# A change to a kernel

A Trainium2 kernel in raw Bass. Each change is traced through the code before it is run; then its result is given, and at the end why.

## The inputs

From the reference program:

~~~python
D_MODEL = 1024
BATCH = 1
SEQ = 512
DEPTH = 2
N_HEADS = 16
N_KV_HEADS = 2
HEAD_DIM = 64
GROUP = N_HEADS // N_KV_HEADS
ROT_DIM = HEAD_DIM // 4
ROPE_THETA = 500000.0
WINDOW = 128
BLOCK = 128
CONV_CH = D_MODEL // 2
CONV_WIDTH = 31
D_FF = -(-(8 * D_MODEL) // (3 * 256)) * 256
EPS = 1e-6
Q_W = N_HEADS * HEAD_DIM
KV_W = N_KV_HEADS * HEAD_DIM
IN_W = Q_W + 2 * KV_W + 2 * CONV_CH + 2 * D_MODEL
SPLITS = tuple(int(s) for s in np.cumsum([Q_W, KV_W, KV_W, CONV_CH, CONV_CH, D_MODEL])[:])
DEPTH_2 = 1
EXPAND = 2
D_MIX = EXPAND * D_MODEL
D_SSD = D_MIX // 2
D_SB = D_MIX - D_SSD
N_SSD_HEADS = D_SSD // HEAD_DIM
N_SB_HEADS = D_SB // HEAD_DIM
SSD_GROUPS = 2
SSD_STATE = 128
CONV_WIDTH_2 = 4
D_CONV = D_SSD + 2 * SSD_GROUPS * SSD_STATE
SSD_CHUNK = 128
SB_BLOCK = 128
D_FF_2 = -(-8 * D_MODEL // (3 * 256)) * 256
N_MOD = 6
IN_SPLITS = [int(s) for s in np.cumsum([D_SSD, D_CONV, N_SSD_HEADS, D_SB, D_SB])]
D_IN_PROJ = IN_SPLITS[-1] + D_SB
def setup_inputs(seed=0):
    out = dict(first_inputs(seed))
    for name, value in second_inputs(seed + 1).items():
        if name != "x":
            out[name + "_2"] = value
    return out
def setup_inputs(seed=0):
    import zlib
    import numpy as np
    out = dict(_drawn_inputs(seed))
    spreads = {}
    factors = {'norm_mix': 4.391,
     'q_norm': 8.0,
     'k_norm': 8.0,
     'sinks': 8.0,
     'conv_b': 2.93,
     'conv_ln_g': 5.027,
     'conv_ln_b': 5.571,
     'norm_ffn': 2.827,
     'b_ada_2': 5.878,
     'norm1_w_2': 8.0,
     'conv_b_2': 64.0,
     'd_skip_2': 200.0,
     'ssd_norm_w_2': 173.07,
     'q_norm_w_2': 80.627,
     'k_norm_w_2': 86.918,
     'norm2_w_2': 22.727}
    for name, (base, spread) in spreads.items():
        noise = np.random.default_rng([zlib.crc32(name.encode()), seed]).standard_normal(out[name].shape)
        drawn = base * np.exp(spread * noise) if base else spread * noise
        out[name] = __import__('jax').numpy.asarray(drawn.astype(out[name].dtype))
    for name, factor in factors.items():
        out[name] = (out[name] * factor).astype(out[name].dtype)
    return out
~~~

## The kernel

This version passes the check below. Parts that the changes do not touch are left out, as marked.

~~~python
import concourse.bass as bass
from concourse import mybir
from contextlib import ExitStack
F32, F32R, BF16, I32 = mybir.dt.float32, mybir.dt.float32r, mybir.dt.bfloat16, mybir.dt.int32
ACT, ALU = mybir.ActivationFunctionType, mybir.AluOpType
AX = mybir.AxisListType
P, T, D = 128, 512, 1024
KT = D // P
BLK = T // P
DEPTH = 2
HD, NH = 64, 16
FT = 22
# ... lines 13 to 22 left out
    at, out = 0, {}
# ... lines 24 to 27 left out
LAYER_PARAMS, LAYER_COLS = columns([("norm_mix", KT), ("norm_ffn", KT), ("qk_gain", 9), ("sink", NH),
# ... lines 29 to 34 left out
CONSTS, N_CONSTS = columns([("ident", P), ("ones", P), ("halves", 64), ("later", P), ("keep", P), ("swap", P),
                            ("cos", T), ("sin", T)])
def build(nc, x_t, stream, ada, params, consts, masks, spreads, out_t):
    ctx = ExitStack()
    with ctx:
# ... lines 40 to 50 left out
        tmp = sb("tmp", [P, 6, T])
# ... lines 52 to 55 left out
        rstd_q, rstd_k = root[0:NH, :], rstd[0:NH, :]
# ... lines 57 to 61 left out
        neg_sink = sb("neg_sink", [P, NH])
# ... lines 63 to 66 left out
        with ExitStack() as region:
# ... lines 68 to 72 left out
            v_t, v = sb("v_t", [P, T], F32, region), sb("v", [P, BLK, P], F32, region)
            glu = sb("glu", [P, CT, T + TAPS - 1], F32, region)
            conv = sb("conv", [P, CT, T], F32, region)
            q_floor, k_root, k_rstd = (sb(n, [P, w], F32, region) for n, w in (("q_floor", BLK), ("k_root", 2 * BLK), ("k_rstd", 2 * BLK)))
            q_root, q_scale, q_minus = (sb(n, [P, BLK * NH], F32, region) for n in ("q_root", "q_scale", "q_minus"))
# ... lines 78 to 86 left out
        with ExitStack() as region:
            xc = sb("xc", [P, XT, T], F32, region)
            xg = sb("xg", [P, BLK, D], F32, region)
# ... lines 90 to 92 left out
            with ExitStack() as before_heads:
                bn = sb("bn", [P, 2, BLK, P], F32, before_heads)
# ... lines 95 to 97 left out
                to_end, whole = sb("to_end", [P, BLK, NH], F32, before_heads), sb("whole", [P, BLK, NH], F32, before_heads)
            sb("under_v2", [P, BLK, D], F32, region)
            acs_t = sb("acs_t", [P, T], F32, region)
            dt_acs = sb("dt_acs", [P, 2, BLK, NH], F32, region)
        with ExitStack() as region:
            sh_ = sb("ssd_h", [P, KT, T], F32R, region)
            with ExitStack() as early:
                spread2 = sb("spread2", [NH, 8, P], F32, early)
            sp1 = sb("sp1", [P, 2048], F32, region)
            sl_ = sb("ssd_l", [P, KT, T], F32R, region)
            q2, k2 = sb("q2", [P, KT, T], F32, region), sb("k2", [P, KT, T], F32, region)
            v2 = sb("v2", [P, BLK, D], F32, region)
            ls1 = sb("ls1", [P, 1280], F32, region)
# ... lines 111 to 122 stand in the diff
        hi_ready, lo_ready = stage("hi_ready"), stage("lo_ready")
        used = stage("used")
        eps_ready = stage("eps_ready")
        consts_ready = stage("consts_ready")
        sq_ready, sq_used = stage("sq_ready"), stage("sq_used")
        root_ready, rstd_ready = stage("root_ready"), stage("rstd_ready")
        hh_ready, hl_ready = stage("hh_ready"), stage("hl_ready")
        x_new = stage("x_new")
        lin_free = stage("lin_free")
# ... lines 132 to 154 left out
        logit_ready, abs_ready, log_exp, log1p_ready, soft_ready, cum_ready, weight_ready, o_ready, oh_ready, ol_ready = (
            stage(n) for n in ("logit_ready", "abs_ready", "log_exp", "log1p_ready", "soft_ready", "cum_ready", "weight_ready", "o_ready", "oh_ready", "ol_ready"))
# ... lines 157 to 164 left out
        suffix_ready = stage("suffix_ready")
# ... lines 166 to 178 left out
        minus_later, keep = cst_of("later"), cst_of("keep")
        minus_ones = swap
# ... lines 181 to 193 left out
        SSD_FIRST, SSD_STEP = 2, 6
        TAPS_U, TAPS_Q = [0, 0, 4, 5, 5, 5], [5, 3, 3, 6, 6, 6, 6, 6]
        LN_TMP = [0, 1, 4, 5]
        PAIRS = NH // 2
        def ssd_tile_after(t, i):
            n = SSD_FIRST * KT + SSD_STEP * t + i + 1
            return n // KT - 1 if n % KT == 0 else None
        v_tmp = [root, rstd]
        within = [[tmp[:, 2, :], tmp[:, 3, :]], [cos, sin]]
# ... lines 203 to 208 left out
        def _(sp):
            sp.dma_start(par[:, :], params).then_inc(params_in, 16)
            sp.dma_start(raw[:, 0, :], stream[0]).then_inc(raw_in[0], 16)
            first = CONSTS["keep"][0]
            sp.dma_start(cst[:, 0:first], consts[:, 0:first]).then_inc(consts_in, 16)
            sp.dma_start(raw[:, 1, :], stream[1]).then_inc(raw_in[1], 16)
            sp.dma_start(cst[:, first:], consts[:, first:]).then_inc(tables_in, 16)
# ... lines 216 to 229 left out
        def _(pool):
# ... lines 231 to 246 left out
            def tap(l, j):
# ... lines 248 to 255 left out
                if j == TAPS - 1:
                    pool.wait_ge(pool_linked, added)
                    nc.gpsimd.tensor_scalar(acc, acc, 0.5, par_l(l, "conv_b"), ALU.mult, ALU.add).then_inc(pool_conv, 1)
# ... lines 259 to 274 left out
        def _(act):
            links = [0]
            def link(instruction):
                links[0] += 1
                instruction.then_inc(act_linked, 1)
                act.wait_ge(act_linked, links[0])
# ... lines 281 to 291 left out
            def square(item, src):
                if item >= 2:
                    act.wait_ge(sq_used, item - 1)
                af(tmp[:, item % 2, :], src, ACT.Square).then_inc(sq_ready, 1)
            def root_of(item, dst, src, mean):
                act.wait_ge(sq_used, item)
                af(dst, src, ACT.Sqrt, bias=eps[0:src.shape[0], :], scale=mean).then_inc(root_ready, 1)
            def root_of_sum(n):
                act.wait_ge(sum_ready, n)
                if n <= N1:
                    af(root[:, :], bank[:, 4, :], ACT.Sqrt, bias=eps[:, :], scale=1.0 / D).then_inc(root_ready, 1)
                else:
                    af(rms[:, :], bank[:, 4, 0:BLK], ACT.Sqrt, bias=eps[:, :], scale=1.0 / D).then_inc(root_ready, 1)
# ... lines 305 to 310 left out
            for l in range(DEPTH):
                c0, m0, s0 = l * C_LAYER, l * M_LAYER, l * SQ_LAYER
                for t in range(KT):
# ... lines 314 to 318 left out
                    af(hh[:, t, :], x[:, t, :], ACT.Copy, scale=par_l(l, "norm_mix", t)).then_inc(hh_ready, 1)
# ... lines 320 to 322 left out
                for t in range(CT):
                    round_chunk(c0 + C_U + 2 * t + RW)
                    act.wait_ge(lin_free, m0 + M_U + 2 * t + 1)
                    af(tmp[:, 2 + t % 2, :], tmp[:, 2 + t % 2, :], ACT.Tanh, scale=0.5).then_inc(half_tanh, 1)
# ... lines 327 to 343 left out
                def gate(g):
# ... lines 345 to 347 left out
                    af(th[:, 1 - g // 8, g % 8, :], tmp[:, 2 + g % 2, :], ACT.Tanh, scale=0.5).then_inc(gate_tanh, 1)
# ... lines 349 to 351 left out
                def exps(g):
# ... lines 353 to 358 left out
                    for i in range(4):
                        kv, at = i // 2, n * NH + 2 * (2 * j + i % 2) + i // 2
                        af(prob[:, g % 2, i, lo:], bank[:, b + kv, (i % 2) * 2 * P + lo:(i % 2 + 1) * 2 * P], ACT.Exp,
                           bias=neg_max[:, g % 2, i:i + 1], scale=q_scale[:, at:at + 1], accum_out=den[:, g % 2, i:i + 1])
                    act.wait_ge(max_ready, 2 * (16 * l + g) + 2)
                    af(sink_exp[:, g % 2, :], sink_arg[:, g % 2, :], ACT.Exp).then_inc(exp_ready, 1)
                def merged_hi(m):
                    act.wait_ge(merged, KT * l + m + 1)
                    af(mh[:, m, :], tmp[:, 4 + m % 2, :], ACT.Copy, scale=0.5).then_inc(mh_ready, 1)
# ... lines 368 to 371 left out
                for g in range(16):
# ... lines 373 to 388 left out
                    if g == 11:
                        for t in range(CT):
                            act.wait_ge(conv_normed, CT * l + t + 1)
                            af(conv[:, t, :], conv[:, t, :], ACT.Silu, bias=par_l(l, "ln_b", t), scale=par_l(l, "ln_g", t)).then_inc(silu_ready, 1)
# ... lines 393 to 409 left out
                for t in range(KT):
# ... lines 411 to 414 left out
                    af(hh[:, t, :], x[:, t, :], ACT.Copy, scale=par_l(l, "norm_ffn", t)).then_inc(hh_ready, 1)
                root_of_sum(2 * l + 2)
                cg, mg, pg = c0 + C_GU, l * M_LAYER + M_GU, l * FT
                with act.Fori(0, FT // 2) as i:
                    for p in range(2):
# ... lines 420 to 424 left out
                        af(ah[:, bass.ts(i * 2 + p, T)], tmp[:, 4 + p, :], ACT.Copy).then_inc(ah_ready, 1)
# ... lines 426 to 438 left out
            def scaled_tiles(nu, shift):
                n = nu - N1
                def scale(t):
# ... lines 442 to 444 left out
                    af(tmp[:, 4 + t % 2, :], tmp[:, 2 + t % 2, :], ACT.Identity,
                       bias=mod[:, shift + t:shift + t + 1], scale=mod_gain[:, n, t:t + 1]).then_inc(scaled, 1)
# ... lines 447 to 452 left out
            link(af(touched[:, :], eps[:, :], ACT.Sqrt))
# ... lines 454 to 459 left out
            af(neg_a[:, :], par_m("a_log"), ACT.Exp).then_inc(neg_a_ready, 1)
            for i in range(XT):
# ... lines 462 to 464 left out
                af(xc[:, i, :], xc[:, i, :], ACT.Silu, bias=par_m("conv_b", i)).then_inc(xc_ready, 1)
            round_chunk(CB + B_DT + RW)
            act.wait_ge(lin_free, MB + M_DT + 1)
            link(af(acs_t[:, :], dt_t[:, :], ACT.Abs))
            link(af(acs_t[:, :], acs_t[:, :], ACT.Exp, scale=-1.0))
            af(acs_t[:, :], acs_t[:, :], ACT.Ln, bias=1.0).then_inc(dt_log, 1)
            for t in range(KT):
                act.wait_ge(used, CB + B_Z + t + 1)
                round_chunk(CB + B_Z + t + RW)
                if t == 3:
                    act.wait_ge(end_ready, 1)
                    af(whole[:, :, :].rearrange("p a b -> p (a b)"), bank[:, 5, 0:BLK * NH], ACT.Exp)
                    act.wait_ge(end_diff, 1)
                    af(to_end[:, :, :], to_end[:, :, :], ACT.Exp).then_inc(end_exp, 1)
# ... lines 479 to 490 left out
            def put_v(t):
                act.wait_ge(v2_turned, t + 1)
                af(v2[:, :, t * P:t * P + P], bank[:, 7, :].rearrange("p (a b) -> p a b", a=BLK), ACT.Copy).then_inc(v2_out, 1)
            for t in range(KT):
                for e in range(2):
                    act.wait_ge(run_diff, 2 * t + e + 1)
                    af(within[t % 2][e], within[t % 2][e], ACT.Exp).then_inc(diff_exp, 1)
# ... lines 498 to 500 left out
                for e in range(2):
                    af(across[e], bank[:, e, :], ACT.Exp).then_inc(run_exp, 1)
# ... lines 503 to 515 left out
            act.dma_start(spread2[:, :, :], spreads[0:NH, 0:8, :]).then_inc(spread2_in, 16)
# ... lines 517 to 519 left out
            for i in range(16):
# ... lines 521 to 523 left out
                square(SB + S_HEADS + i, q2[:, i, :] if i < 8 else k2[:, i - 8, :])
                if i == 8:
                    root_of(SB + S_HEADS + 8, rstd_q, bank[0:NH, 6, :], 1.0 / HD)
            root_of(SB + S_HEADS + 16, rstd_k, bank[0:NH, 7, :], 1.0 / HD)
            for t in range(SSD_FIRST):
                act.wait_ge(used, CB + B_WO + t + 1)
                round_chunk(CB + B_WO + t + RW)
            def heads_out(t):
                act.wait_ge(o_ready, t + 1)
# ... lines 533 to 548 stand in the diff
                        act.wait_ge(used, CB + B_WO + m + 1)
                        round_chunk(CB + B_WO + m + RW)
            heads_out(PAIRS - 1)
            link(af(touched[:, :], eps[:, :], ACT.Sqrt))
            for t in range(KT):
                act.wait_ge(used, CB + B_WO + KT + t + 1)
                round_chunk(CB + B_WO + KT + t + RW)
                act.wait_ge(x_new, XN + t + 1)
                square(SB + S_NORM2 + t, x[:, t, :])
# ... lines 558 to 560 left out
            with act.Fori(0, FT // 2) as i:
                for p in range(2):
# ... lines 563 to 567 left out
                    af(ah[:, bass.ts(i * 2 + p, T)], tmp[:, 4 + p, :], ACT.Copy).then_inc(ah_ready, 1)
# ... lines 569 to 573 left out
        def _(dve):
            links = [0]
            tt, ts, stt = nc.vector.tensor_tensor, nc.vector.tensor_scalar, nc.vector.scalar_tensor_tensor
            roots = [0]
            def link(instruction):
                links[0] += 1
                instruction.then_inc(dve_linked, 1)
                dve.wait_ge(dve_linked, links[0])
            def invert(dst, src):
                roots[0] += 1
                dve.wait_ge(root_ready, roots[0])
                nc.vector.reciprocal(dst, src).then_inc(rstd_ready, 1)
                dve.wait_ge(rstd_ready, roots[0])
            def add_square(item, t):
# ... lines 588 to 590 left out
                if t == 1:
                    tt(root[:, :], tmp[:, item % 2, :], tmp[:, 1 - item % 2, :], ALU.add).then_inc(sq_used, 2)
                else:
                    dve.wait_ge(sq_used, item + t)
                    tt(root[:, :], root[:, :], tmp[:, (item + t) % 2, :], ALU.add).then_inc(sq_used, 1)
            nc.vector.memset(eps[:, :], EPS).then_inc(eps_ready, 1)
            dve.wait_ge(params_in, 16)
            for l in range(DEPTH):
                c0, m0 = l * C_LAYER, l * M_LAYER
                def gained_rest(nu, t, gain):
                    dve.wait_ge(hh_ready, 8 * nu + t + 1)
                    stt(hl[:, t, :], x[:, t, :], gain, hh[:, t, :].bitcast(F32), ALU.mult, ALU.subtract).then_inc(hl_ready, 1)
# ... lines 603 to 606 left out
                def modulation():
                    dve.wait_ge(mod_sum, l + 1)
                    tt(mod[:, 24 * l:24 * l + 24], bank[:, 0, 0:24], par_m("b_ada", 24 * l, 24), ALU.add).then_inc(mod_ready, 1)
# ... lines 610 to 617 left out
                link(ts(neg_sink[:, :], par_l(l, "sink", 0, NH), -1.0, None, ALU.mult))
                link(nc.vector.memset(glu[:, :, 0:TAPS - 1], 0.0))
                dve.wait_ge(sum_ready, 2 * l + 1)
                ts(q_floor[:, :], bank[:, 5, 0:BLK], HD * EPS / D, HD * EPS * EPS, ALU.mult, ALU.add)
# ... lines 622 to 624 left out
                def taps(n):
                    for t, j in own[tapped[0]:tapped[0] + n]:
                        w, acc = par_l(l, "conv_w", t * TAPS + j), bank[:, 4 + t, :]
                        if j == 0:
                            link(ts(acc, glu[:, t, 0:T], w, None, ALU.mult))
                        else:
                            link(stt(acc, glu[:, t, j:j + T], w, acc, ALU.mult, ALU.add))
                        if j == TAPS - 1:
                            ts(conv[:, t, :], acc, 0.5, par_l(l, "conv_b", t), ALU.mult, ALU.add).then_inc(conv_ready, 1)
                    tapped[0] += n
                for t in range(CT):
# ... lines 636 to 649 left out
                    stt(glu[:, t, TAPS - 1:], tmp[:, 2 + t % 2, :], 1.0, tmp[:, 5, :], ALU.add, ALU.mult).then_inc(glu_ready, 1)
# ... lines 651 to 660 left out
                for t in range(KT):
# ... lines 662 to 666 left out
                    stt(q[:, t, :], bank[:, M_Q[t] % 4, :], gain, cos, ALU.mult, ALU.mult).then_inc(lin_free, 1)
                    if t:
                        turned_q(t - 1)
                    if t == 1:
                        invert(k_rstd[:, :], k_root[:, :])
                        nc.vector.tensor_copy(tmp[:, 2, :].rearrange("p (a b) -> p a b", b=HD), k_rstd[:, :].unsqueeze(2).to_broadcast([P, 2 * BLK, HD])).then_inc(k_wide, 1)
                        dve.wait_ge(k_spread, l + 1)
                        dve.wait_ge(lin_free, m0 + M_K + 1)
                        stt(k[:, :], k[:, :], par_l(l, "qk_gain", 0), bank[:, M_KSPREAD % 4, :], ALU.mult, ALU.mult).then_inc(lin_free, 1)
                    if t == 2:
# ... lines 677 to 679 left out
                        tt(k[:, :], k[:, :], tmp[:, 3, :], ALU.add).then_inc(k_ready, 1)
# ... lines 681 to 692 left out
                nc.vector.tensor_copy(v[:, :, :], bank[:, M_VT % 4, :].rearrange("p (a b) -> p a b", a=BLK)).then_inc(lin_free, 1)
# ... lines 694 to 700 left out
                def maxima(g):
# ... lines 702 to 711 left out
                    tt(pairs_of(sink_arg[:, s, :]), of_heads(par_l(l, "sink", 0, NH)), pairs_of(neg_max[:, s, :]), ALU.add).then_inc(max_ready, 1)
# ... lines 713 to 720 left out
                def gate_attention(m):
                    dve.wait_ge(gate_tanh, 16 * l + m + 1)
                    stt(q[:, m, :], th[:, 1, m, :], 1.0, q[:, m, :], ALU.add, ALU.mult).then_inc(gated, 1)
# ... lines 724 to 726 left out
                def gate_conv(m, b):
# ... lines 728 to 732 left out
                    stt(th[:, 0, m, :], th[:, 0, m, :], 1.0, bank[:, b, :], ALU.add, ALU.mult).then_inc(co_out, 1)
                def merge(m):
# ... lines 735 to 739 left out
                    tt(tmp[:, 4 + m % 2, :], th[:, 0, m, :], q[:, m, :], ALU.add).then_inc(merged, 1)
                def merged_rest(m):
                    dve.wait_ge(mh_ready, KT * l + m + 1)
                    stt(ml[:, m, :], tmp[:, 4 + m % 2, :], 0.5, mh[:, m, :].bitcast(F32), ALU.mult, ALU.subtract).then_inc(ml_ready, 1)
                maxima(0)
                normalise(0)
                for g in range(16):
                    if g == 7:
                        dve.wait_ge(mean_ready, l + 1)
                        ts(tmp[:, 5, :], bank[:, 6, :], -1.0 / (CT * P), None, ALU.mult).then_inc(mean_out, 1)
                    if g == 9:
                        dve.wait_ge(ln_summed, l + 1)
                        ts(tmp[:, 5, :], bank[:, 6, :], 1.0 / (CT * P), EPS, ALU.mult, ALU.add).then_inc(var_out, 1)
                    if g < 15:
                        maxima(g + 1)
                    if g == 6:
# ... lines 756 to 759 left out
                        tt(tmp[:, 5, :], tmp[:, 4, :], tmp[:, 5, :], ALU.add).then_inc(conv_summed, 1)
                    if g == 7:
                        dve.wait_ge(mean_out, l + 1)
                        for t in range(CT):
                            tt(conv[:, t, :], conv[:, t, :], tmp[:, 5, :], ALU.add).then_inc(centred, 1)
                    if g == 8:
# ... lines 766 to 768 left out
                        tt(tmp[:, 0, :], tmp[:, 0, :], tmp[:, 4, :], ALU.add).then_inc(sq_used, CT)
# ... lines 770 to 806 left out
                for t in range(KT):
                    dve.wait_ge(used, c0 + C_WO + t + 1)
                    tt(x[:, t, :], x[:, t, :], bank[:, t % 4, :], ALU.add).then_inc(x_new, 1)
# ... lines 810 to 816 left out
                with dve.Fori(0, FT // 2) as i:
                    for p in range(2):
# ... lines 819 to 829 left out
                        tt(al[:, bass.ts(i * 2 + p, T)], tmp[:, 4 + p, :], ah[:, bass.ts(i * 2 + p, T)].bitcast(F32), ALU.subtract).then_inc(al_ready, 1)
                dve.wait_ge(cond_ready, 1)
                for a in range(24):
# ... lines 833 to 835 left out
                    if kk:
                        stt(acc, w, c_k, acc, ALU.mult, ALU.add).then_inc(ada_used, 1)
                    else:
                        ts(acc, w, c_k, None, ALU.mult).then_inc(ada_used, 1)
                    dve.wait_ge(ada_used, 24 * l + a + 1)
                for t in range(KT):
# ... lines 842 to 845 left out
                    tt(x[:, t, :], x[:, t, :], bank[:, t, :], ALU.add).then_inc(x_new, 1)
# ... lines 847 to 856 left out
            def scaled_tiles(nu, shift, half):
                n = nu - N1
                link(stt(mod_gain[:, n, :], mod[:, shift + 8:shift + 16], 1.0, par_m(half, 0, KT), ALU.add, ALU.mult))
                ts(q_gain[:, :], par_m("q_gain"), HD ** -0.5, None, ALU.mult).then_inc(mod_ready, 1)
# ... lines 861 to 888 left out
            ts(dt_t[:, :], bank[:, (MB + M_DT) % 4, :], par_m("dt_bias"), None, ALU.add).then_inc(lin_free, 1)
# ... lines 890 to 899 left out
            nc.vector.tensor_copy(dt_acs[:, :, :, :].rearrange("p a b c -> p (a b c)"), bank[:, 4, 0:2 * BLK * NH]).then_inc(dt_acs_ready, 1)
# ... lines 901 to 903 left out
            tt(to_end[:, :, :].rearrange("p a b -> p (a b)"), bank[:, 5, 0:BLK * NH], acs_n.rearrange("p a b -> p (a b)"), ALU.subtract).then_inc(end_diff, 1)
            for g in range(2):
                dve.wait_ge(cb_ready, g + 1)
                tt(cb[:, g, :].rearrange("p (a b) -> p a b", a=BLK), bank[:, 6, :].rearrange("p (a b) -> p a b", a=BLK) if g == 0 else bank[:, 7, :].rearrange("p (a b) -> p a b", a=BLK),
                                 keep.unsqueeze(1).to_broadcast([P, BLK, P]), ALU.mult).then_inc(cb_out, 1)
# ... lines 909 to 917 left out
            per_head = lambda ap: ap.unsqueeze(2).to_broadcast([P, NH, HD])
            for b in range(3):
# ... lines 920 to 926 left out
                else:
                    dve.wait_ge(state_out, b)
                    link(tt(heads_of(carried[:, b, :]), heads_of(carried[:, b - 1, :]), per_head(whole[:, b, :]), ALU.mult))
                    tt(carried[:, b, :], carried[:, b, :], st, ALU.add).then_inc(state_out, 1)
            blocks_of = lambda ap: ap.rearrange("p (a b) -> p a b", a=BLK)
            def run_differences(t):
# ... lines 933 to 935 left out
                for e in range(2):
                    h, dst = 2 * t + e, within[t % 2][e]
                    link(tt(blocks_of(dst), blocks_of(bank[:, e, :]), acs_n[:, :, h].unsqueeze(2).to_broadcast([P, BLK, P]), ALU.subtract))
                    ts(dst, dst, 0.0, None, ALU.min).then_inc(run_diff, 1)
            def finish_y(t):
                dve.wait_ge(y_ready, t + 1)
                link(stt(xc[:, t, :], xc[:, t, :], par_m("d_skip", t), bank[:, 2 + t % 2, :], ALU.mult, ALU.add))
# ... lines 943 to 945 left out
            for t in range(KT):
                g = t // 4
                for e in range(2):
                    dve.wait_ge(diff_exp, 2 * t + e + 1)
                    tt(within[t % 2][e], within[t % 2][e], cb[:, g, :], ALU.mult).then_inc(within_ready, 1)
# ... lines 951 to 962 left out
            for t in range(KT):
                stt(z[:, t, :], z[:, t, :], par_m("ssd_norm", t), rstd[:, :] if t < 4 else tmp[:, 2, :], ALU.mult, ALU.mult).then_inc(y_normed, 1)
# ... lines 965 to 967 left out
            def norm_head(i):
                dst, gain = (q2[:, i, :], q_gain[:, :]) if i < 8 else (k2[:, i - 8, :], par_m("k_gain"))
                dve.wait_ge(rb2_ready, i + 1)
                stt(dst, dst, gain, bank[:, 4 + i % 2, :], ALU.mult, ALU.mult).then_inc(qk2_normed, 1)
# ... lines 972 to 978 left out
                if i in (11, 12, 13, 14):
                    norm_head(2 * (i - 11))
                    norm_head(2 * (i - 11) + 1)
            def add_ssd(t):
                dve.wait_ge(used, CB + B_WO + t + 1)
                stt(x[:, t, :], bank[:, 6, :], mod[:, 16 + t:17 + t], x[:, t, :], ALU.mult, ALU.add).then_inc(ssd_added, 1)
            invert(rstd_k, rstd_k)
            add_ssd(0)
# ... lines 987 to 1005 stand in the diff
            def add_ssd_after(t, i):
                if ssd_tile_after(t, i) is not None:
# ... lines 1008 to 1019 stand in the diff
            heads_out(PAIRS - 1)
            for t in range(KT):
                dve.wait_ge(used, CB + B_WO + KT + t + 1)
                stt(x[:, t, :], bank[:, (MB + M_OUT + t) % 4, :], mod[:, 16 + t:17 + t], x[:, t, :], ALU.mult, ALU.add).then_inc(x_new, 1)
                if t:
                    add_square(SB + S_NORM2, t - 1)
            add_square(SB + S_NORM2, KT - 1)
            scaled_tiles(N2, 24, "norm2")
            cg, pg = CB + B_GU, DEPTH * FT
            with dve.Fori(0, FT // 2) as i:
                for p in range(2):
# ... lines 1031 to 1035 left out
                    tt(al[:, bass.ts(i * 2 + p, T)], tmp[:, 4 + p, :], ah[:, bass.ts(i * 2 + p, T)].bitcast(F32), ALU.subtract).then_inc(al_ready, 1)
            for t in range(KT):
# ... lines 1038 to 1041 left out
                stt(x[:, t, :], bank[:, t, :], mod[:, 40 + t:41 + t], x[:, t, :], ALU.mult, ALU.add).then_inc(x_new, 1)
        @block.tensor
        def _(pe):
            mm = nc.tensor.matmul
            def three(dst, slot, blk, xh, xl, start, stop):
                w = slice(blk * P, blk * P + P)
                mm(dst, wh[:, slot, w], xh, start=start, stop=False)
                mm(dst, wh[:, slot, w], xl, start=False, stop=False)
                return mm(dst, wl[:, slot, w], xh, start=False, stop=stop)
# ... lines 1051 to 1056 left out
            def sum_squares(item, dst, weights, start, stop):
                pe.wait_ge(sq_ready, item + 1)
                mm(dst, weights, tmp[:, item % 2, :], start=start, stop=stop).then_inc(sq_used, 1)
            def sum_of_squares(last_item):
                pe.wait_ge(sq_used, last_item + 1)
                mm(bank[:, 4, :], ones, root[:, :], start=True, stop=True).then_inc(sum_ready, 1)
            def sum_both_ways(last_item):
                pe.wait_ge(sq_used, last_item + 1)
                mm(bank[:, 4, :], ones, root[:, :], start=True, stop=True)
                for b in range(BLK):
                    last = mm(bank[:, 5, b:b + 1], root[:, b * P:b * P + P], ones[:, 0:1], start=True, stop=True)
                last.then_inc(sum_ready, 1)
            def spread_rms(n):
                for b in range(BLK):
                    last = mm(bank[:, 4, b:b + 1], root[:, b * P:b * P + P], ones[:, 0:1], start=True, stop=True)
                last.then_inc(sum_ready, 1)
                pe.wait_ge(rstd_ready, RB + 1 if n == 0 else RB + 6)
                for b in range(BLK):
                    last = mm(bank[:, 5, b * P:b * P + P], rms[:, b:b + 1].to_broadcast([P, P]), ident, start=True, stop=True)
                last.then_inc(rms_spread, 1)
            def modulation(l):
                pe.wait_ge(x_new, 16 * l + 9)
                pe.wait_ge(ada_used, 24 * (l + 1))
                for f in range(24):
                    last = mm(bank[:, 0, f:f + 1], ada_acc[:, f // KT, (f % KT) * P:(f % KT) * P + P], ones[:, 0:1], start=True, stop=True)
                last.then_inc(mod_sum, 1)
            pe.wait_ge(consts_in, 16)
            for l in range(DEPTH):
# ... lines 1085 to 1095 left out
                def head_sums(i):
# ... lines 1097 to 1099 left out
                    for n in range(BLK):
                        at = KSUM + 2 * n if i == 0 else QSUM + n * NH + 2 * (i - 1)
                        last = mm(bank[:, 4, at:at + 2], tmp[:, (s0 + SQ_QK + i) % 2, n * P:n * P + P], halves[:, 30:32], start=True, stop=True)
                    last.then_inc(sq_used, 1)
                def swap_q(t):
                    pe.wait_ge(lin_free, m0 + max(M_SWAP[t] - 3, M_Q[t] + 1))
                    mm(bank[:, M_SWAP[t] % 4, :], swap, tmp[:, 4 + t % 2, :], start=True, stop=True).then_inc(q_swapped, 1)
# ... lines 1107 to 1119 left out
                for t in range(1, KT):
# ... lines 1121 to 1129 left out
                    if t == 2:
                        pe.wait_ge(lin_free, m0 + M_KSPREAD + 1)
                        mm(bank[:, M_KSWAP % 4, :], swap, k[:, :], start=True, stop=True).then_inc(k_swapped, 1)
# ... lines 1133 to 1181 left out
                for g in range(16):
                    n, j = group(g)
                    if g == 7:
                        pe.wait_ge(conv_summed, l + 1)
                        pe.wait_ge(gate_free, 16 * l + g + EARLY_GATES)
                        mm(bank[:, 6, :], ones, tmp[:, 5, :], start=True, stop=True).then_inc(mean_ready, 1)
                    if g == 9:
                        pe.wait_ge(sq_used, s0 + SQ_LN + CT)
                        pe.wait_ge(gate_free, 16 * l + g + EARLY_GATES)
                        mm(bank[:, 6, :], ones, tmp[:, LN_TMP[0], :], start=True, stop=True).then_inc(ln_summed, 1)
# ... lines 1192 to 1359 left out
            halves_of = [slice(0, HD), slice(HD, P)]
            running(0)
            for t in range(KT):
# ... lines 1363 to 1373 left out
                for b in range(BLK):
                    at = slice(b * P, b * P + P)
                    for e, half in enumerate(halves_of):
                        mm(bank[half, 2 + t % 2, at], xg[:, b, t * P + e * HD:t * P + e * HD + HD], within[t % 2][e][:, at],
                           start=b == 0, stop=b == 0, skip_group_check=True)
                pe.wait_ge(across_ready, 2 * t + 2)
                for b in range(1, BLK):
                    at = slice(b * P, b * P + P)
                    for e, half in enumerate(halves_of):
                        last = mm(bank[half, 2 + t % 2, at], carried[:, b - 1, t * P + e * HD:t * P + e * HD + HD], across[e][:, at],
                                  start=False, stop=True, skip_group_check=True)
# ... lines 1385 to 1389 left out
            def spread_heads(i):
# ... lines 1391 to 1395 left out
                mm(bank[:, 4 + i % 2, :], spread2[:, i % 8, :], rstd_q if i < 8 else rstd_k, start=True, stop=True).then_inc(rb2_ready, 1)
            def head_squares(i):
# ... lines 1398 to 1400 left out
                sum_squares(SB + S_HEADS + i, bank[0:NH, 6 + i // 8, :], halves[:, 30 - 2 * j:46 - 2 * j], j == 0, j == 7)
            for i in range(16):
                if i < 4:
                    pe.wait_ge(y_out, KT)
                    pe.wait_ge(run_exp, NH)
# ... lines 1406 to 1416 left out
            def ssd_block(n):
                t, kk = n // KT, n % KT
                c = CB + B_WO + t
                if kk == 0:
                    pe.wait_ge(lo_ready, c + 1)
                    if t:
                        pe.wait_ge(ssd_added, t)
                    else:
                        pe.wait_ge(ssdl_ready, KT)
                        pe.wait_ge(qk2_normed, 8)
                last = three(bank[:, 6, :], c % RW, kk, sh_[:, kk, :], sl_[:, kk, :], kk == 0, kk == KT - 1)
                if kk == KT - 1:
                    last.then_inc(used, 1)
            for n in range(KT):
                ssd_block(n)
            for n in range(KT):
                spread_heads(8 + n)
                ssd_block(KT + n)
            def logits(t):
                if t == 0:
# ... lines 1437 to 1473 stand in the diff
                    pe.wait_ge(v2_out, KT)
                for j in range(BLK):
                    for e, half in enumerate(halves_of):
                        at = SB_AT[j]
                        last = mm(bank[half, 7, j * P:T], v2[:, j, t * P + e * HD:t * P + e * HD + HD], soft[e][:, at:at + T - j * P],
                                  start=j == 0, stop=j == 3)
                last.then_inc(o_ready, 1)
# ... lines 1481 to 1500 stand in the diff
                tile(c, c % RW, (MB + M_OUT + t) % 4, hh, hl, (lambda kk: pe.wait_ge(ol_ready, kk + 1)) if t == 0 else lambda kk: None)
            pe.wait_ge(sq_used, SB + S_NORM2 + KT)
            spread_rms(1)
            pe.wait_ge(x_new, XN + 8)
            cg, pg = CB + B_GU, DEPTH * FT
            for s in range(4):
                pe.wait_ge(ffn_act, pg + s // 2 - 1)
                tile(cg + s, (cg + s) % RW, s, hh, hl, (lambda kk: pe.wait_ge(hl_ready, 8 * N2 + kk + 1)) if s == 0 else lambda kk: None)
            with pe.Fori(1, FT // 2) as i:
# ... lines 1510 to 1515 left out
            down(cd, cd % RW, bass.ts(0, T), True, False, (ffn_act, pg + FT))
            pe.wait_ge(al_ready, pg + FT)
            with pe.Fori(0, (FT - 2) // RW) as i:
                for s in range(RW):
                    down(i * RW + (cd + 1 + s), (cd + 1 + s) % RW, bass.ts(i * RW + (1 + s), T), False, False)
            down(cd + FT - 1, (cd + FT - 1) % RW, bass.ts(FT - 1, T), False, True)
def arrange(inputs):
    import numpy as np
    f = {name: np.asarray(a) for name, a in inputs.items()}
    heads = np.arange(NH * HD).reshape(NH, HD)
    pairs = np.stack([heads[:NH // 2], heads[NH // 2:]], axis=1).reshape(-1)
# ... lines 1527 to 1534 left out
    for l in range(DEPTH):
        w = f["w_in"][l]
        at = np.cumsum([0, NH * HD, P, P, CT * P, CT * P, D, D])
# ... lines 1538 to 1544 left out
        cols += [col(f["norm_mix"][l]), col(f["norm_ffn"][l]), two(f["k_norm"][l]), np.repeat(two(f["q_norm"][l]), 8, axis=1),
                 np.broadcast_to(f["sinks"][l][None], (P, NH)),
# ... lines 1547 to 1549 left out
    at = np.cumsum([0, D, XT * P, NH, D, D, D])
    wz, wxbc, wdt, wq, wk, wv = (w[:, a:b] for a, b in zip(at[:-1], at[1:]))
    wdt = np.concatenate([wdt, np.zeros((D, HD - NH), w.dtype)] * 2, axis=1)
# ... lines 1553 to 1555 left out
    few = lambda v: np.concatenate([v, np.zeros(HD - NH, v.dtype)] * 2)[:, None]
# ... lines 1557 to 1594 left out
    row, tile_, at = np.arange(32)[:, None, None], np.arange(16)[None, :, None], i[None, None, :]
# ... lines 1596 to 1612 left out
~~~

## The check

Each version is built for the chip and then run in the instruction-level simulator with its race detector on. The run must end, and the outputs must be finite and agree with the reference within bounds. A version can fail by a data race, a semaphore race, a deadlock, NaN or inf, wrong values, a read of memory that it has not written, or a refusal by the build. The simulator fills memory that was never written with NaN and refuses most reads of bytes that still belong to an earlier tile.

## Change 1, to the kernel above

~~~diff
--- before.py
+++ after.py
@@ -111,12 +111,14 @@
         bank = ctx.enter_context(nc.psum_tensor("bank", [P, 8, T], F32))
         flat = bank[:, :, :].rearrange("p a t -> p (a t)")
         tmp_flat = tmp[:, :, :].rearrange("p a t -> p (a t)")
-        SB_AT, SB_ALL = {0: 0, 1: 512, 3: 896, 2: 1024}, 1280
-        SB_BASE = [0, 3 * T]
+        SB_AT, SB_ALL, SB_FIRST = {0: 0, 1: 512, 2: 896, 3: 1152}, 1280, 896
+        SB_BANK = [{j: (3 * e + min(j, 2)) * T + (2 * P if j == 3 else 0) for j in range(BLK)} for e in range(2)]
+        part_at = [slice(SB_FIRST, SB_ALL), slice(0, SB_FIRST)]
+        part_cols = [SB_ALL - SB_FIRST, SB_FIRST]
         soft = [tmp_flat[:, 0:SB_ALL], sp1[:, 0:SB_ALL]]
         log1p = [tmp_flat[:, SB_ALL:2 * SB_ALL], ls1[:, :]]
         later_soft = [tmp_flat[:, 2 * SB_ALL:2 * SB_ALL + 3 * P], sp1[:, SB_ALL:SB_ALL + 3 * P]]
-        logit = [flat[:, at:at + SB_ALL] for at in SB_BASE]
+        logit = [[flat[:, SB_BANK[e][2]:SB_BANK[e][2] + part_cols[0]], flat[:, SB_BANK[e][0]:SB_BANK[e][0] + part_cols[1]]] for e in range(2)]
         params_in, consts_in, tables_in, masks_in = (stage(n) for n in ("params_in", "consts_in", "tables_in", "masks_in"))
         x_in = [stage(f"x_in{i}") for i in range(4)]
         raw_in = [stage(f"raw_in{i}") for i in range(RR)]
@@ -533,16 +535,20 @@
                 af(hh[:, t, :], bank[:, 7, :], ACT.Copy).then_inc(oh_ready, 1)
             for t in range(PAIRS):
                 for e in range(2):
-                    act.wait_ge(abs_ready, 2 * t + e + 1)
-                    af(log1p[e], log1p[e], ACT.Exp, scale=-1.0).then_inc(log_exp, 1)
+                    for p in range(2):
+                        act.wait_ge(abs_ready, 4 * t + 2 * e + p + 1)
+                        af(log1p[e][:, part_at[p]], log1p[e][:, part_at[p]], ACT.Exp, scale=-1.0).then_inc(log_exp, 1)
                 for e in range(2):
-                    act.wait_ge(log_exp, 2 * t + e + 1)
-                    af(log1p[e], log1p[e], ACT.Ln, bias=1.0).then_inc(log1p_ready, 1)
+                    for p in range(2):
+                        act.wait_ge(log_exp, 4 * t + 2 * e + p + 1)
+                        af(log1p[e][:, part_at[p]], log1p[e][:, part_at[p]], ACT.Ln, bias=1.0).then_inc(log1p_ready, 1)
                 if t:
                     heads_out(t - 1)
                 for e in range(2):
-                    act.wait_ge(cum_ready, 2 * t + e + 1)
-                    af(soft[e], logit[e], ACT.Exp).then_inc(weight_ready, 1)
+                    for p in range(2):
+                        act.wait_ge(suffix_ready, 4 * t + 2 * e + 2)
+                        act.wait_ge(cum_ready, 4 * t + 2 * e + p + 1)
+                        af(soft[e][:, part_at[p]], logit[e][p], ACT.Exp).then_inc(weight_ready, 1)
                 for i in range(SSD_STEP):
                     m = ssd_tile_after(t, i)
                     if m is not None:
@@ -987,19 +993,22 @@
             for i in range(8, 16):
                 norm_head(i)
             add_ssd(1)
-            def absolute(t, e):
+            def absolute(t, e, p):
                 dve.wait_ge(logit_ready, 2 * t + e + 1)
-                ts(log1p[e].bitcast(I32), logit[e].bitcast(I32), 0x7FFFFFFF, None, ALU.bitwise_and).then_inc(abs_ready, 1)
-            def softplus(t, e):
-                dve.wait_ge(log1p_ready, 2 * t + e + 1)
+                ts(log1p[e][:, part_at[p]].bitcast(I32), logit[e][p].bitcast(I32), 0x7FFFFFFF, None, ALU.bitwise_and).then_inc(abs_ready, 1)
+            def softplus(t, e, p):
+                dve.wait_ge(log1p_ready, 4 * t + 2 * e + p + 1)
                 if t:
                     dve.wait_ge(o_ready, t)
-                stt(soft[e], logit[e], 0.0, log1p[e], ALU.max, ALU.add).then_inc(soft_ready, 1)
-                dve.wait_ge(soft_ready, 2 * t + e + 1)
+                stt(soft[e][:, part_at[p]], logit[e][p], 0.0, log1p[e][:, part_at[p]], ALU.max, ALU.add).then_inc(soft_ready, 1)
+                dve.wait_ge(soft_ready, 4 * t + 2 * e + p + 1)
                 s1, s2, s3 = (soft[e][:, SB_AT[j]:SB_AT[j] + T - j * P] for j in (1, 2, 3))
-                link(tt(later_soft[e][:, 2 * P:3 * P], s2[:, P:2 * P], s3, ALU.add))
-                tt(later_soft[e][:, 0:P], s1[:, P:2 * P], s2[:, 0:P], ALU.add)
-                tt(later_soft[e][:, P:2 * P], s1[:, 2 * P:3 * P], later_soft[e][:, 2 * P:3 * P], ALU.add).then_inc(suffix_ready, 1)
+                if p == 0:
+                    tt(later_soft[e][:, 2 * P:3 * P], s2[:, P:2 * P], s3, ALU.add).then_inc(suffix_ready, 1)
+                else:
+                    tt(later_soft[e][:, 0:P], s1[:, P:2 * P], s2[:, 0:P], ALU.add)
+                    dve.wait_ge(suffix_ready, 4 * t + 2 * e + 1)
+                    tt(later_soft[e][:, P:2 * P], s1[:, 2 * P:3 * P], later_soft[e][:, 2 * P:3 * P], ALU.add).then_inc(suffix_ready, 1)
             def heads_out(t):
                 dve.wait_ge(oh_ready, t + 1)
                 tt(hl[:, t, :], bank[:, 7, :], hh[:, t, :].bitcast(F32), ALU.subtract).then_inc(ol_ready, 1)
@@ -1008,12 +1017,14 @@
                     add_ssd(ssd_tile_after(t, i))
             nc.vector.memset(minus_ones, -1.0).then_inc(minus_ready, 1)
             for t in range(PAIRS):
-                absolute(t, 0)
-                absolute(t, 1)
+                for e in range(2):
+                    absolute(t, e, 0)
+                    absolute(t, e, 1)
                 add_ssd_after(t, 1)
-                softplus(t, 0)
-                softplus(t, 1)
                 add_ssd_after(t, 3)
+                for e in range(2):
+                    softplus(t, e, 0)
+                    softplus(t, e, 1)
                 if t:
                     heads_out(t - 1)
                 add_ssd_after(t, 5)
@@ -1437,37 +1448,43 @@
                     pe.wait_ge(qk2_normed, 16)
                     pe.wait_ge(lin_free, MB + M_OUT)
                 else:
-                    pe.wait_ge(weight_ready, 2 * t)
-                for j in (0, 1, 3, 2):
+                    pe.wait_ge(weight_ready, 4 * t - 1)
+                for j in (2, 3, 1, 0):
                     n = T - j * P
+                    if j == 1 and t:
+                        pe.wait_ge(weight_ready, 4 * t)
                     for e, half in enumerate(halves_of):
-                        at = SB_BASE[e] + SB_AT[j]
+                        at = SB_BANK[e][j]
                         mm(flat[:, at:at + n], k2[half, t, j * P:j * P + P], q2[half, t, j * P:T], start=j != 3, stop=False, skip_group_check=True)
                 for e in range(2):
-                    for j in (0, 1, 3, 2):
-                        at = SB_BASE[e] + SB_AT[j]
+                    for j in (2, 3, 1, 0):
+                        at = SB_BANK[e][j]
                         last = mm(flat[:, at:at + P], ident_bf[:, :], diag_mask[:, :], start=False, stop=True, skip_group_check=True)
                     last.then_inc(logit_ready, 1)
             def later_sums(h):
                 e = h % 2
-                pe.wait_ge(soft_ready, h + 1)
+                def within(j):
+                    at, n = SB_BANK[e][j], T - j * P
+                    return mm(flat[:, at:at + n], minus_later, soft[e][:, SB_AT[j]:SB_AT[j] + n], start=False, stop=True, skip_group_check=True)
+                def after(j, first, end, src):
+                    at = SB_BANK[e][j]
+                    return mm(flat[:, at + first * P:at + end * P], minus_ones, src, start=False, stop=True, skip_group_check=True)
+                pe.wait_ge(soft_ready, 2 * h + 1)
                 if h == 0:
                     pe.wait_ge(minus_ready, 1)
-                for j in (2, 3, 1, 0):
-                    at, n = SB_BASE[e] + SB_AT[j], T - j * P
-                    src = soft[e][:, SB_AT[j]:SB_AT[j] + n]
-                    last = mm(flat[:, at:at + n], minus_later, src, start=False, stop=True, skip_group_check=True)
-                    if j == 1:
-                        pe.wait_ge(suffix_ready, h + 1)
-                    if j < 3:
-                        nxt = SB_AT[j + 1]
-                        last = mm(flat[:, at + P:at + 2 * P], minus_ones, soft[e][:, nxt:nxt + P], start=False, stop=True, skip_group_check=True)
-                    if j < 2:
-                        last = mm(flat[:, at + 2 * P:at + n], minus_ones, later_soft[e][:, 0:2 * P] if j == 0 else later_soft[e][:, 2 * P:3 * P],
-                                  start=False, stop=True, skip_group_check=True)
-                last.then_inc(cum_ready, 1)
+                within(2)
+                within(3)
+                after(2, 1, 2, soft[e][:, SB_AT[3]:SB_AT[3] + P]).then_inc(cum_ready, 1)
+                pe.wait_ge(soft_ready, 2 * h + 2)
+                within(1)
+                within(0)
+                after(1, 1, 2, soft[e][:, SB_AT[2]:SB_AT[2] + P])
+                after(0, 1, 2, soft[e][:, SB_AT[1]:SB_AT[1] + P])
+                pe.wait_ge(suffix_ready, 2 * h + 2)
+                after(1, 2, 3, later_soft[e][:, 2 * P:3 * P])
+                after(0, 2, 4, later_soft[e][:, 0:2 * P]).then_inc(cum_ready, 1)
             def values(t):
-                pe.wait_ge(weight_ready, 2 * t + 2)
+                pe.wait_ge(weight_ready, 4 * t + 4)
                 if t:
                     pe.wait_ge(ol_ready, t)
                 else:
@@ -1481,20 +1498,17 @@
             for t in range(PAIRS):
                 n = SSD_FIRST * KT + SSD_STEP * t
                 logits(t)
-                ssd_block(n)
-                ssd_block(n + 1)
-                if t:
-                    values(t - 1)
-                ssd_block(n + 2)
-                ssd_block(n + 3)
+                cover = 4 if ssd_tile_after(t, 3) is not None else 2
+                for i in range(SSD_STEP):
+                    if i == cover and t:
+                        values(t - 1)
+                    ssd_block(n + i)
                 later_sums(2 * t)
                 later_sums(2 * t + 1)
-                ssd_block(n + 4)
-                ssd_block(n + 5)
             values(PAIRS - 1)
             for t in range(KT):
                 if t < 4:
-                    pe.wait_ge(weight_ready, NH)
+                    pe.wait_ge(weight_ready, 2 * NH)
                 else:
                     pe.wait_ge(x_new, XN + t - 3)
                 c = CB + B_WO + KT + t
~~~

### Trace

1. Hunks in order.
- Layout: `SB_AT` becomes {0:0, 1:512, 2:896, 3:1152}. `SB_BANK[e][j]` replaces `SB_BASE`. `part_at` splits `soft`/`log1p` into 896:1280 (p=0) and 0:896 (p=1). `logit[e]` becomes two PSUM views.
- ACT: Exp, Ln and the final Exp are split per part. They touch `abs_ready`, `log_exp`, `log1p_ready`, `suffix_ready`, `cum_ready`, `weight_ready`.
- DVE `absolute`/`softplus`: split per part; `suffix_ready` is raised twice per head, and one `link` goes.
- DVE loop: `add_ssd_after(t, 3)` moves ahead of the softpluses.
- PE `logits`, `later_sums`, `values`: new order, banks and counts on `weight_ready`, `soft_ready`, `suffix_ready`, `cum_ready`.
- PE loop: all six `ssd_block`s precede `later_sums`; `values(t-1)` sits at `cover`. The tail waits `weight_ready` at `2 * NH`.

2. Layout, e=0. `SB_BANK` gives j=0 at 0 (512 columns, bank 0), j=1 at 512 (384, bank 1), j=2 at 1024 (256, bank 2), j=3 at 1280 (128, bank 2 columns 256:384). For e=1 the banks are 3, 4, 5. `logit[e][0]` is bank 3e+2, columns 0:384, matching soft 896:1280 (j=2 for 256, then j=3 for 128). `logit[e][1]` is 896 contiguous columns over banks 3e and 3e+1, matching soft 0:896. Each matmul remains within one bank. The widths 384 + 896 equal 1280.

3. Does j=3 accumulate on stale data? `start=j != 3` with order (2, 3, 1, 0): j=2 starts bank 3e+2 and clears its bits, sets those of columns 0:256, then j=3 without start finds clear bits in 256:384 and overwrites. By the Trainium skill's PSUM page that is the permitted sharing of a bank. The two `half` row tiles go to banks 0-2 and 3-5, never one bank. The old placement of j=3 beside j=1 is gone consistently.

4. Does `logits(t)` overwrite banks that ACT still reads? `weight_ready` rises in the order e0p0, e0p1, e1p0, e1p1. At t=1 the wait is 3: e0 wholly read, and e1 part 0 read, so banks 2 and 5 are free. ACT may still read banks 3 and 4; `if j == 1 and t: pe.wait_ge(weight_ready, 4 * t)` stands before those are written. At t=7 the values are 27 and 28, same meaning. Closed.

5. Counts for Exp/Ln. `absolute` runs e0p0, e0p1, e1p0, e1p1, raising `abs_ready` 4t+1..4t+4; ACT waits `4 * t + 2 * e + p + 1`. `log_exp` and `log1p_ready` follow the same order. At t=7 the last is 32. `bitwise_and` keeps int32 views on both sides, 4-byte, legal.

6. `softplus`. With h=2t+e, `soft_ready` reaches 2h+1 after p=0 and 2h+2 after p=1. For p=0, `s2[:, P:2 * P]` is soft 1024:1152 and s3 is 1152:1280, both in part 0, just waited for. For p=1, `s1[:, P:2 * P]` plus `s2[:, 0:P]`, then the sum that reads `later_soft` 2P:3P after `dve.wait_ge(suffix_ready, 4 * t + 2 * e + 1)`; this replaces the removed `link`. The first p=1 add raises no semaphore, but is followed by a raising DVE instruction whose completion comes after it on the FIFO queue. The writes to `soft` and `later_soft` over last iteration's PE reads follow `dve.wait_ge(o_ready, t)`, and `values(t-1)` stands after `later_sums` of t-1 on PE.

7. Bank sharing in `later_sums`. After `soft_ready` 2h+1, PE writes bank 3e+2 while DVE may read banks 3e and 3e+1 for p=1: different banks. After `soft_ready` 2h+2 PE writes 3e and 3e+1, and ACT may read bank 3e+2 after `cum_ready` 2h+1: different banks again. The PSUM side closes.

8. What about the SBUF side of that early release? ACT's p=0 instruction is `af(soft[e][:, part_at[0]], logit[e][0], ACT.Exp)`, which overwrites soft 896:1280 in place. Its waits are `suffix_ready` at 4t+2e+2 = 2h+2 and `cum_ready` at 4t+2e+1 = 2h+1. PE raises `cum_ready` to 2h+1 on `after(2, 1, 2, soft[e][:, SB_AT[3]:SB_AT[3] + P])`. PE readers of soft 896:1280 before that: `within(2)`, `within(3)`, and this `after`; covered. Later PE readers: `within(1)` reads 512:896, `within(0)` reads 0:512, and then `after(1, 1, 2, soft[e][:, SB_AT[2]:SB_AT[2] + P])` reads 896:1024. That slice belongs to part 0.

9. Does the other wait cover that read? `suffix_ready` 2h+2 is raised by DVE's last `later_soft` add. It proves that DVE has finished reading s2, but DVE waits on nothing PE does after `soft_ready` 2h+2. For t=0, e=0: DVE raises `soft_ready` to 2, then does two 128-column adds and raises `suffix_ready` to 2. PE from `soft_ready` 2 runs `within(1)` (384 columns), `within(0)` (512 columns), then the read of 896:1024. ACT, with `cum_ready` already 1, may start its Exp as soon as `suffix_ready` is 2. No increment by that PE read, or by a later PE instruction, stands among ACT's waits: the second `cum_ready` increment is at 2h+2 and is waited only by p=1. The earlier `act.wait_ge` counts are all older. The read and the write of soft[e] 896:1024 are unordered. If ACT wins, the matmul subtracts exponentials in place of softplus values.

10. The remaining operands: `after(0, 1, 2, soft[SB_AT[1]])` reads 512:640, in part 1, whose overwrite waits `cum_ready` 2h+2. The `later_soft` sources are separate columns (tmp_flat 2560:2944, sp1 1280:1664), not touched by ACT's Exp. So exactly one 128-column read per head is exposed.

11. Deadlock? `ssd_tile_after` with n=16+6t+i+1 ends tiles at (1,1), (2,3), (3,5), (5,1), (6,3), (7,5). At t=2, `cover` is 4: blocks 0..3, `values(1)`, then block 4 waits for `ssd_added`; DVE does `add_ssd_after(2, 3)` before softplus, so it arrives. At t=1, block 2 waits for `add_ssd_after(1, 1)`, also before softplus. At t=3 the tile ends at i=5, and DVE adds it after `heads_out(2)`, needed only by t=4 block 0. `softplus` waits `o_ready` t from `values(t-1)`, which precedes `later_sums`. ACT's `heads_out(t-1)` waits on the same. The definition of `RW` and `round_chunk` are left out; the printed calls show no cycle.

12. Tail: `values(t)` waits `weight_ready` 4t+4, and the output tiles wait 32 = 4·8, the final count. These close.

13. The counts, banks and accumulation hold. The deciding fault is step 9: on every head ACT's Exp of part 0 writes soft 896:1024 with nothing ordering it after PE's `after(1, 1, 2, ...)` read. The missing order exists from t=0, e=0, ahead of any wrong value reaching an output. The forecast is a data race reported by the race detector.

Verdict before the run: it fails with a data race (chance of passing: 4 in 100).

### Result

The version failed with a data race.

~~~text
RaceCondition: Single-core race (core 0)
WRITE(tmp) without proper synchronization with prior op READ(tmp) which is PE instruction #7513, but this WRITE is only synchronized with PE instructions through #7510.
Prior Instruction I-11754 :  PE Matmult out=[dt.float32@bank_set+640:[[4096, 128], [1, 128]]] in=[dt.float32@tmp_set+896:[[3072, 128], [1, 128]], dt.float32@cst_set+576:[[1728, 128], [1, 128]]] start_tensor_calc=False stop_tensor_calc=True tile_size=(128, 128) tile_position=(0, 0) 
Current Instruction I-2492 : ACT Activation wait:S[cum_ready]>=1 out=[dt.float32@tmp_set+896:[[3072, 128], [1, 384]]] in=[dt.float32@bank_set+1024:[[4096, 128], [1, 384]], 0, 1, 0] func=ActivationFunctionType.Exp  update:S[weight_ready]++1
~~~

## Trying a fix

Step 9 found this. The matmul into `bank` column 640 that reads `tmp` column 896 is `after(1, 1, 2, ...)` at e=0, PE #7513; the ACT Exp over `tmp` 896:1280 waits `cum_ready` 1, which covers only PE #7510. That read must precede the increment.

~~~diff
--- before.py
+++ after.py
@@ -1475,9 +1475,9 @@
                 within(2)
                 within(3)
-                after(2, 1, 2, soft[e][:, SB_AT[3]:SB_AT[3] + P]).then_inc(cum_ready, 1)
+                after(2, 1, 2, soft[e][:, SB_AT[3]:SB_AT[3] + P])
                 pe.wait_ge(soft_ready, 2 * h + 2)
+                after(1, 1, 2, soft[e][:, SB_AT[2]:SB_AT[2] + P]).then_inc(cum_ready, 1)
                 within(1)
                 within(0)
-                after(1, 1, 2, soft[e][:, SB_AT[2]:SB_AT[2] + P])
                 after(0, 1, 2, soft[e][:, SB_AT[1]:SB_AT[1] + P])
                 pe.wait_ge(suffix_ready, 2 * h + 2)
~~~

The last PE read of part 0 of `soft` now raises `cum_ready` to 2h+1, so the first Exp follows every such read while `within(1)` and `within(0)` may still run. The matmul stays behind `soft_ready` 2h+2, when DVE has finished with bank 3e+1, and addition order there changes only rounding. Each head still raises `cum_ready` twice. The remaining risk is a hidden second fault in the new loop order or in left-out lines. Chance of passing: 88 in 100.

The patched version passed the check.

The patched version passed the check and was not run on a chip. The patch cures the fault: the order it adds is the order needed. ACT's Exp of part 0 now also waits for one matmul behind `soft_ready` 2h+2, but may still overlap `within(1)` and `within(0)`. The forecast's "The last PE read of part 0 of `soft`" is too wide: `values(t)` reads that part later, behind `weight_ready`. No other printed place needs mending.

## Why change 1 failed

The message supplies the rule: one engine's write needs synchronization with another engine's prior read of the same bytes. The Trainium skill's architecture page says that engines run in parallel, ordered only by semaphores, and calls unsynced access a real hazard. Before the change, the single `last.then_inc(cum_ready, 1)` came after every read of `soft[e]` in `later_sums`. A chip could therefore subtract exponentials instead of softplus values; the failing version was not run on one.

The trace in hindsight. The forecast of a data race was right, and steps 8 and 9 decided it. The patched version settles the doubts on counts, bank sharing and deadlock in the simulator, since it keeps all of the change except the place of one matmul and of one increment. `round_chunk` and `RW` stayed unseen in step 11.

To carry over. When one completion count is split so that a consumer can overwrite part of a buffer in place, list every read of that part's old values, including cross-terms issued in the later half, and check that each is ordered before an increment the overwriter waits for.
